# A change to a kernel

A Trainium2 kernel in Tile. Each change is traced through the code before it is run; then its result is given, and at the end why.

## The inputs

From the reference program:

~~~python
D_MODEL = 1024
BATCH = 1
SEQ = 1024
DEPTH = 2
N_MEM = 256
X_HEADS = 4
X_HEAD_DIM = 128
X_WIDTH = X_HEADS * X_HEAD_DIM
MLA_HEADS = 12
QK_NOPE = 128
QK_ROPE = 64
V_HEAD = 128
Q_LORA = 384
KV_LORA = 256
ROPE_THETA = 10000.0
MIX_WIDTH = MLA_HEADS * V_HEAD
INNER = MIX_WIDTH + X_WIDTH
RWKV_HEAD = 64
RWKV_HEADS = MIX_WIDTH // RWKV_HEAD
DECAY_LORA = 64
ICLR_LORA = 64
GN_EPS = 64e-5
NORM_EPS = 1e-6
Q_BLOCK = 128
N_MIXERS = 2
N_MLA = (DEPTH + 1) // 2
N_RWKV = DEPTH // 2
MLA_IN = Q_LORA + KV_LORA + QK_ROPE + X_WIDTH + INNER
RWKV_SHIFT = 3 * MIX_WIDTH + DECAY_LORA + ICLR_LORA
RWKV_IN = RWKV_SHIFT + X_WIDTH + INNER
kernel_name = 'hybrid_mla_rwkv7_memxattn_gated'
_first_inputs = setup_inputs
_narrow_inputs = setup_inputs
~~~

The reference program's inputs, by name, type and shape:

~~~text
x: float32 [1, 1024, 1024]
mem: float32 [1, 256, 1024]
positions: int32 [1, 1024]
norm_g: float32 [2, 1024]
mem_norm_g: float32 [2, 1024]
w_mem_kv: float32 [2, 1024, 1024]
w_in_mla: float32 [1, 1024, 3264]
mla_q_norm_g: float32 [1, 384]
mla_kv_norm_g: float32 [1, 256]
mla_w_uq: float32 [1, 384, 2304]
mla_w_ukv: float32 [1, 256, 3072]
w_in_rwkv: float32 [1, 1024, 7296]
rwkv_mu: float32 [1, 4736]
rwkv_w0: float32 [1, 1536]
rwkv_w2: float32 [1, 64, 1536]
rwkv_a0: float32 [1, 1536]
rwkv_a2: float32 [1, 64, 1536]
rwkv_k_k: float32 [1, 1536]
rwkv_k_a: float32 [1, 1536]
rwkv_r_k: float32 [1, 1536]
rwkv_gn_w: float32 [1, 1536]
rwkv_gn_b: float32 [1, 1536]
w_out: float32 [2, 2048, 1024]
final_g: float32 [1024]
~~~

## The kernel

This version passes the check below. Parts that the changes do not touch are left out, as marked.

~~~python
from contextlib import ExitStack
import numpy as np
import concourse.bass as bass
from concourse import mybir
F32 = mybir.dt.float32
F32R = mybir.dt.float32r
BF16 = mybir.dt.bfloat16
I32 = mybir.dt.int32
AF = mybir.ActivationFunctionType
ALU = mybir.AluOpType
AX = mybir.AxisListType
PSUM = bass.MemoryType.PSUM
DRAM = bass.MemoryType.DRAM
P = 128
T = 512
S = 1024
D = 1024
NH = 12
C0 = float(np.exp(-0.5))
S0 = (10, 10, 0)
B0 = 12
MH = (12, 13, 14, 15)
EG = 1
AHEAD = 5
OP = 88
PRE = 28
SC, NM = 11, 11
F0 = ((20, 4), (21, 4), (22, 4), (23, 8), (24, 14), (25, 10))
F1 = ((24, 1), (25, 12), (26, 18), (27, 6))
ATT_SCALE = float(192.0 ** -0.5)
MEM_SCALE = float(128.0 ** -0.5)
NEG = -1.0e30
EPS_N, EPS_G = 1e-6, 64e-5
NEWTON = 3
TWO_PI = 6.283185307179586
HALF_PI = 1.5707963267948966
RC1 = 6.28125
RC2 = float(np.float32(round((TWO_PI - RC1) * 2.0**21) / 2.0**21))
RC3 = float(np.float32(TWO_PI - RC1 - RC2))
CCOL, CONES, CI, CB, CAM, CU = 0, 8, 16, 144, 272, 528
NCST = CU + 256
PNG, PMG, PFG, PQG, PKVG, PMU, PW0 = 0, 16, 32, 40, 43, 45, 82
PA0, PKK, PKA, PRK, PGW, PGB = PW0 + 12, PW0 + 24, PW0 + 36, PW0 + 48, PW0 + 60, PW0 + 72
NPRM = PW0 + 84
def interleave(*gens):
    live = [[0, n, g] for g, n in gens]
    while live:
        it = min(live, key=lambda x: (x[0] + 1) / x[1])
        it[0] += 1
        if next(it[2], "end") == "end":
            live.remove(it)
class Build:
    def __init__(self, tc, A, st):
        self.tc, self.nc, self.A = tc, tc.nc, A
        self.n = 0
        pool = lambda name, bufs, **kw: st.enter_context(tc.tile_pool(name=name, bufs=bufs, **kw))
        self.const = pool("const", 1)
        self.wp = pool("w", 4)
        self.w2p = pool("w2", 1)
        self.ws = pool("ws", 4)
        self.smp = pool("sm", 4)
        self.heap = pool("heap", 54)
        self.heap2 = pool("heap2", 12)
        self.mmp = pool("mmp", 2, space=PSUM)
        self.dram = pool("dram", 1, space=DRAM)
        self.ysp = [None, None]
        dt = lambda s: self.dram.tile([P, T], F32, tag=s, name=s)
        self.mkd = [[dt(f"mk{l}{i}") for i in range(2)] for l in range(2)]
        self.mvd = [[dt(f"mv{l}{i}") for i in range(2)] for l in range(2)]
        self.carry = [self.dram.tile([P, P], F32, tag=f"cr{p}", name=f"cr{p}") for p in range(NH)]
        self.setup()
    def name(self, s):
        self.n += 1
        return f"{s}_{self.n}"
    def g(self, shape=(P, T), dt=F32, s="g"):
        return self.heap.tile(list(shape), dt, tag="g", name=self.name(s))
    def e(self, s, dt=F32):
        return self.heap2.tile([P, T], dt, tag="e", name=self.name(s))
    def c(self, shape, dt, s):
        return self.const.tile(list(shape), dt, tag=s, name=s)
    def setup(self):
        nc, A = self.nc, self.A
        self.cst = self.c([P, NCST], F32, "cst")
        self.prm = self.c([P, NPRM], F32, "prm")
        nc.sync.dma_start(self.prm[:], A["prm"])
        nc.sync.dma_start(self.cst[:, :CB], A["cst"][:, :CB])
        self.ident = self.cst[:, CI : CI + P]
        self.ones = self.cst[:, CONES : CONES + 2]
        self.bones = self.cst[:, CB : CB + P]
        self.col = lambda i: self.cst[:, CCOL + i : CCOL + i + 1]
        self.omu = self.c([P, 37], F32, "omu")
        nc.vector.tensor_scalar(self.omu[:], self.prm[:, PMU : PMU + 37], -1.0, 1.0, ALU.mult, ALU.add)
        self.oka = self.c([P, 12], F32, "oka")
        nc.vector.tensor_scalar(self.oka[:], self.prm[:, PKA : PKA + 12], -1.0, 1.0, ALU.mult, ALU.add)
    def pc(self, i):
        return self.prm[:, i : i + 1]
    def split(self, hi, lo, src):
        self.nc.scalar.copy(hi, src)
        self.nc.vector.tensor_sub(lo, src, hi.bitcast(F32))
    def split_scaled(self, src, scale, s):
        hi, lo = self.g(dt=F32R, s=s + "h"), self.g(dt=F32R, s=s + "l")
        self.nc.scalar.activation(hi[:], src, AF.Copy, scale=scale)
        self.nc.vector.scalar_tensor_tensor(lo[:], src, scale, hi[:].bitcast(F32), ALU.mult, ALU.subtract)
        return hi, lo
    def split_g(self, src, s):
        hi, lo = self.g(dt=F32R, s=s + "h"), self.g(dt=F32R, s=s + "l")
        self.split(hi[:], lo[:], src)
        return hi, lo
    def weights(self, src, cols=1024, shared=False):
        nc = self.nc
        res = []
        for c in range(0, cols, T):
            n = min(T, cols - c)
            raw = self.wp.tile([P, T], F32, tag="wr", name=self.name("wr"))
            hi = self.ws.tile([P, T], F32R, tag="wh", name=self.name("wh"))
            lo = self.ws.tile([P, T], F32R, tag="wl", name=self.name("wl"))
            nc.sync.dma_start(raw[:, :n], src[:, c : c + n])
            nc.scalar.copy(hi[:, :n], raw[:, :n])
            sub = nc.vector.tensor_sub if shared and len(res) % 2 else nc.gpsimd.tensor_sub
# ... lines 120 to 122 left out
    def mm3(self, ps, a, b, start, stop):
        mm = self.nc.tensor.matmul
        mm(ps, a[0], b[0], start=start, stop=False)
        mm(ps, a[0], b[1], start=False, stop=False)
        mm(ps, a[1], b[0], start=False, stop=stop)
    def mmt(self):
        return self.mmp.tile([P, T], F32, tag="mm", name=self.name("mm"))
    def gemm(self, ps, w, x, K, cw=128, begin=True, end=True):
        per = T // cw
        for k in range(K):
            hi, lo = w[k // per]
            o = (k % per) * cw
            self.mm3(ps, (hi[:, o : o + cw], lo[:, o : o + cw]), x[k], begin and k == 0, end and k == K - 1)
    def squares(self, acc, x, N=T):
        nc = self.nc
        if acc is None:
            acc = self.g(s="sqa")
            nc.scalar.activation(acc[:, :N], x, AF.Square)
        else:
            sq = self.g(s="sqb")
            nc.scalar.activation(sq[:, :N], x, AF.Square)
            nc.vector.tensor_add(acc[:, :N], acc[:, :N], sq[:, :N])
        return acc
    def rsqrt(self, q, n):
        V = self.nc.vector
        y, x, u = q[:, :n], q[:, 8 : 8 + n], q[:, 16 : 16 + n]
        V.tensor_scalar(y.bitcast(I32), x.bitcast(I32), 1, None, ALU.arith_shift_right)
        V.tensor_scalar(y.bitcast(I32), y.bitcast(I32), -1.0, float(0x5F3759DF), ALU.mult, ALU.add)
        for _ in range(NEWTON):
            V.tensor_mul(u, y, y)
            V.scalar_tensor_tensor(u, u, -0.5, x, ALU.mult, ALU.mult)
            V.scalar_tensor_tensor(y, u, 1.5, y, ALU.add, ALU.mult)
    def rstd_rows(self, acc, width, aux, N=T):
        nc = self.nc
        n = 2 * N // P
        ps = aux()
        for i in range(0, n, 2):
            nc.tensor.matmul(ps[:, i : i + 2], acc[:, i * 64 : i * 64 + P], self.ones, start=True, stop=True)
        q = self.smp.tile([P, 24], F32, tag="n", bufs=2, name=self.name("n"))
        nc.vector.tensor_scalar(q[:, 8 : 8 + n], ps[:, :n], 1.0 / width, EPS_N, ALU.mult, ALU.add)
        self.rsqrt(q, n)
        w = self.g(s="rw")
        nc.vector.tensor_copy(w[:, :N].rearrange("p (i t) -> p i t", t=P), q[:, 0:n:2].unsqueeze(2).broadcast_to([P, n // 2, P]))
        return w
    def rstd_spread(self, w, aux, N=T, out=None):
        ps = aux()
        for i in range(0, N, P):
            self.nc.tensor.transpose(ps[:, i : i + P], w[:, i : i + P], self.ident)
        r = out or self.g(s="rstd")
        self.nc.scalar.copy(r[:, :N], ps[:, :N])
        return r
    def rstd(self, acc, width, aux, N=T, out=None):
        return self.rstd_spread(self.rstd_rows(acc, width, aux, N), aux, N, out)
    def normed(self, x, gcol, r, N=T):
        t = self.g(s="nrm")
        self.nc.vector.scalar_tensor_tensor(t[:, :N], x, self.pc(gcol), r[:, :N], ALU.mult, ALU.mult)
        return t
    def mem_load(self, aux):
        nc, A = self.nc, self.A
        raw = []
        for i in range(4):
            t = self.g(s="memr")
            nc.sync.dma_start(t[:], A["memT"][:, i * T : (i + 1) * T])
            raw.append(t)
        half = lambda k: raw[k // 2][:, (k % 2) * 256 : (k % 2) * 256 + 256]
        acc = None
        for k in range(8):
            acc = self.squares(acc, half(k), 256)
        return half, self.rstd(acc, D, aux, 256)
# ... lines 192 to 204 left out
    def mem_kv(self, l, ms):
# ... lines 206 to 228 left out
        for i, t in enumerate(mk):
            nc.sync.dma_start(self.mkd[l][i][:].rearrange("p (h m) -> p h m", h=2), t[:])
        for i, t in enumerate(mv):
            nc.sync.dma_start(self.mvd[l][i][:], t[:])
    def softmax(self, segs, out=None):
        nc = self.nc
        sm = self.smp.tile([P, 8], F32, tag="sm", name=self.name("sm"))
# ... lines 236 to 243 left out
        if n > 1:
            nc.vector.tensor_tensor(out=sm[:, 2:3], in0=sm[:, 2:3], in1=sm[:, 3:4], op=ALU.add)
        nc.vector.reciprocal(sm[:, 4:5], sm[:, 2:3])
        for p, (ps, own) in zip(out, segs):
            nc.vector.tensor_scalar_mul(p[:, :own], p[:, :own], sm[:, 4:5])
        return out
    def mem_attn(self, l, h, q, s_tile, pt_tile, o_tile):
        nc = self.nc
        raw = self.g(s="mkr")
        nc.sync.dma_start(raw[:, :256], self.mkd[l][h // 2][:, h % 2 * 256 : h % 2 * 256 + 256])
        src = self.mvd[l][h // 2][:].rearrange("p (b c) -> p b c", b=2)[:, :, h % 2 * P : h % 2 * P + P]
        nc.sync.dma_start(raw[:, 256:].rearrange("p (b c) -> p b c", b=2), src)
        k = self.g(dt=F32R, s="mks")
        self.split(k[:, :256], k[:, 256:], raw[:, :256])
# ... lines 258 to 276 left out
    def out_proj(self, l, hf, xin, fin, ring, tile, groups=((12, 16), (0, 4), (4, 8), (8, 12)), direct=None, held=None, held_tiles=()):
        nc, A = self.nc, self.A
        xs, acc, ys, kept, last = [], None, {}, [], len(groups) - 1
        def load(g):
            raw = []
            for k in range(*groups[g]):
                t = direct(k) if direct else None
                if t is None:
                    t = self.g(s="yr")
                    nc.sync.dma_start(t[:], self.ysp[l][k][hf][:])
                raw.append(t)
            for k, t in zip(range(*groups[g]), raw):
                hi, lo = ring(s="yh", dt=F32R), ring(s="yl", dt=F32R)
                self.split(hi[:], lo[:], t[:])
                ys[k] = (hi[:], lo[:])
        for g, (k0, k1) in enumerate(groups):
# ... lines 293 to 297 left out
            for m in range(8):
                if g == 0:
                    xs.append(self.g(s="xr"))
                    nc.sync.dma_start(xs[m][:], xin(m, hf))
                begin, end, first = True, True, k0
                if hold:
# ... lines 304 to 327 left out
    def norm_split(self, xs, acc, gcol, aux, second=0):
        nc = self.nc
        w = self.rstd_rows(acc, D, aux)
        yield None
        yield None
        r = self.rstd_spread(w, aux)
        for k, x in enumerate(xs):
            nc.vector.scalar_tensor_tensor(x[:], x[:], self.pc(gcol + k), r[:], ALU.mult, ALU.mult)
            hi, lo = ((self.e if k < second else self.g)(s=s, dt=F32R) for s in ("xnh", "xnl"))
            self.split(hi[:], lo[:], x[:])
            yield hi[:], lo[:]
    def layer0(self, ahead):
        nc, A, tc = self.nc, self.A, self.tc
        with ExitStack() as st:
            pool = lambda name, bufs, **kw: st.enter_context(tc.tile_pool(name=name, bufs=bufs, **kw))
# ... lines 343 to 346 left out
            b_tile = lambda: psb.tile([P, T], F32, tag="b", name=self.name("b"))
            t_tile = lambda: pst.tile([P, T], F32, tag="pt", name=self.name("pt"))
            o_tile = lambda: pso.tile([P, T], F32, tag="po", name=self.name("po"))
            tl = lambda shape, dt, s: lp.tile(list(shape), dt, tag=s, name=s)
            xn, rx = [], []
            def load_x(hf):
                raws = [self.g(s="x") for _ in range(8)]
                for k, t in enumerate(raws):
                    nc.sync.dma_start(t[:], A["xT"][k * P : k * P + P, hf * T : hf * T + T])
                yield
                acc, xs = None, []
# ... lines 358 to 371 left out
            def proj(i, hfs=(0, 1)):
                w = self.weights(A["wu0"][i])
                res = []
                for hf in hfs:
                    ps = self.mmt()
                    self.gemm(ps[:], w, xn[hf], 8)
                    t = self.e("u")
                    nc.vector.tensor_mul(t[:], ps[:], rx[hf][:])
                    res.append(t)
                return res
            raw = [[None] * 6 for _ in range(2)]
            def low(hf):
                for i in range(6):
                    w = opening.pop() if opening else self.weights(A["wu0"][i])
                    ps = self.mmt()
                    self.gemm(ps[:], w, xn[hf], 8)
                    t = raw[hf][i] = self.e("c")
                    nc.scalar.copy(t[:], ps[:])
                    nc.vector.tensor_mul(t[:], t[:], rx[hf][:])
                    yield
            def lora(i0, n, gcol, hf, alloc):
                acc = None
                for t in raw[hf][i0 : i0 + n]:
                    acc = self.squares(acc, t[:])
                r = self.rstd(acc, n * P, b_tile)
                res = []
                for i, t in enumerate(raw[hf][i0 : i0 + n]):
                    nc.vector.scalar_tensor_tensor(t[:], t[:], self.pc(gcol + i), r[:], ALU.mult, ALU.mult)
                    hi, lo = (alloc(f"c{x}{i0 + i}{hf}") for x in "hl")
                    self.split(hi[:], lo[:], t[:])
                    res.append((hi[:], lo[:]))
                return res
            cos, sin = tl([P, S], F32, "cos"), tl([P, S], F32, "sin")
            def tables(hf):
                pi = self.heap.tile([P, T], I32, tag="g", name=self.name("pos"))
                nc.sync.dma_start(pi[:], A["pos"][:, hf * T : hf * T + T].broadcast_to([P, T]))
                ang, n = self.g(s="ang"), self.g(s="rn")
                nc.vector.tensor_copy(ang[:], pi[:])
                nc.vector.tensor_scalar_mul(ang[:], ang[:], self.col(0))
                nc.vector.tensor_scalar_mul(n[:], ang[:], 1.0 / TWO_PI)
                ni = self.heap.tile([P, T], I32, tag="g", name=self.name("ni"))
                nc.vector.tensor_copy(ni[:], n[:])
                nc.vector.tensor_copy(n[:], ni[:])
                for rc in (RC1, RC2, RC3):
                    nc.vector.scalar_tensor_tensor(ang[:], n[:], -rc, ang[:], ALU.mult, ALU.add)
                for sg in (1.0, -1.0):
                    nc.vector.tensor_scalar(n[:], ang[:], sg, TWO_PI / 2, ALU.mult, ALU.is_gt)
                    nc.vector.scalar_tensor_tensor(ang[:], n[:], -sg * TWO_PI, ang[:], ALU.mult, ALU.add)
                nc.vector.tensor_scalar(ang[:], ang[:], 3.1415925, -3.1415925, ALU.min, ALU.max)
                sl = slice(hf * T, hf * T + T)
                nc.scalar.activation(sin[:, sl], ang[:], AF.Sin)
                nc.vector.tensor_scalar_mul(sin[:, sl], sin[:, sl], self.col(4))
                nc.vector.scalar_tensor_tensor(n[:], ang[:], -1.0, ang[:], ALU.mult, ALU.max)
                nc.scalar.activation(cos[:, sl], n[:], AF.Sin, bias=self.col(3), scale=-1.0)
            def rope(q, hf):
                sl = slice(hf * T, hf * T + T)
                sw, t = self.g(s="rs"), self.g(s="rt")
                for b in range(4):
                    nc.sync.dma_start(sw[32 * b : 32 * b + 32, :], q[32 * (b ^ 1) : 32 * (b ^ 1) + 32, :])
                nc.vector.tensor_mul(t[:], q[:], cos[:, sl])
                nc.gpsimd.tensor_mul(sw[:], sw[:], sin[:, sl])
                nc.vector.tensor_add(t[:], t[:], sw[:])
                return t
            idb, msk = tl([P, P], BF16, "idb"), tl([P, P], BF16, "msk")
            self.ysp[0] = [[self.dram.tile([P, T], F32, tag=f"y0_{k}_{hf}", name=f"y0_{k}_{hf}") for hf in range(2)] for k in range(16)]
            gsp = [[self.dram.tile([P, T], F32, tag=f"g0_{k}_{hf}", name=f"g0_{k}_{hf}") for hf in range(2)] for k in range(16)]
            cq, ckv, kr = [], [], []
            def lows(hf):
                cq.append(lora(0, 3, PQG, hf, lambda s: tl([P, T], F32R, s)))
                yield
                ckv.append(lora(3, 2, PKVG, hf, lambda s: self.g(dt=F32R, s=s)))
                yield
                kr.append((tl([P, T], F32R, f"krh{hf}"), self.g(dt=F32R, s="krl")))
                self.split(kr[hf][0][:], kr[hf][1][:], rope(raw[hf][5], hf)[:])
                yield
            opening = [self.weights(A["wu0"][0])]
            for _ in load_x(0):
                pass
            later = load_x(1)
            next(later)
            steps = low(0)
            next(steps)
            next(steps)
            nc.sync.dma_start(self.cst[:, CB:], A["cst"][:, CB:])
            nc.vector.tensor_copy(idb[:], self.ident)
            nc.gpsimd.memset(msk[:], 0.0)
# ... lines 458 to 461 left out
            def gate(m):
                res = proj(10 + m)
                for t in res:
                    nc.scalar.activation(t[:], t[:], AF.Silu)
                return res
            def mem_heads():
                for h in range(4):
# ... lines 469 to 472 left out
                    for hf in range(2):
                        q = (qs[hf][0][:], qs[hf][1][:])
                        po = self.mem_attn(0, h, q, b_tile, t_tile, o_tile)
                        y = self.g(s="y")
                        nc.vector.tensor_mul(y[:], po[:], gates[hf][:])
                        nc.sync.dma_start(self.ysp[0][12 + h][hf][:], y[:])
                        yield
            def gates():
                for m in range(12):
                    for hf, t in enumerate(gate(m)):
                        nc.sync.dma_start(gsp[m][hf][:], t[:])
                    yield
            tables(0)
# ... lines 486 to 488 left out
            def memory():
                mem.extend(self.mem_load(b_tile))
                ms.append(self.mem_norm(0, *mem))
                yield
                tables(1)
                yield
# ... lines 495 to 502 left out
            heads = [dict() for _ in range(NH)]
            def project(h):
                hp, hd = h // 2, heads[h]
                rot = []
                if h % 2 == 0:
                    w = self.weights(A["wuq"][12 + hp], 384)
                    hd["qr"], heads[h + 1]["qr"] = [], []
                    for hf in range(2):
                        ps = self.mmt()
                        self.gemm(ps[:], w, cq[hf], 3)
                        q = self.g(s="rq")
                        nc.scalar.activation(q[:], ps[:], AF.Copy, scale=ATT_SCALE)
                        rot.append(rope(q, hf))
                        yield
                hd["qn"], hd["kn"] = [], []
                w = self.weights(A["wuq"][h], 384)
                for hf in range(2):
                    ps = self.mmt()
                    self.gemm(ps[:], w, cq[hf], 3)
                    hd["qn"].append(self.split_scaled(ps[:], ATT_SCALE, "qn"))
                    yield
                w = self.weights(A["wkn"][h], 256)
                for hf in range(2):
                    ps = self.mmt()
                    self.gemm(ps[:], w, ckv[hf], 2)
                    hd["kn"].append(self.split_g(ps[:], "kn"))
                    yield
                for t in rot:
                    a, b = self.g(dt=F32R, s="qsa"), self.g(dt=F32R, s="qsb")
                    nc.scalar.copy(a[0:64, :], t[0:64, :])
                    nc.scalar.copy(b[64:128, :], t[64:128, :])
                    nc.gpsimd.tensor_sub(a[64:128, :], t[0:64, :], a[0:64, :].bitcast(F32))
                    nc.gpsimd.tensor_sub(b[0:64, :], t[64:128, :], b[64:128, :].bitcast(F32))
                    hd["qr"].append(a)
                    heads[h + 1]["qr"].append(b)
                if h % 2 == 0:
                    w = self.weights(A["wv"][hp], 512)[0]
                    hd["v"] = heads[h + 1]["v"] = []
                    for tb in range(4):
                        ps = self.mmt()
                        for j in range(2):
                            t0 = (tb % 2 * 2 + j) * P
                            for k in range(2):
                                c = ckv[tb // 2][k]
                                self.mm3(
                                    ps[:, j * 256 : j * 256 + 256],
                                    (c[0][:, t0 : t0 + P], c[1][:, t0 : t0 + P]),
                                    (w[0][:, k * 256 : k * 256 + 256], w[1][:, k * 256 : k * 256 + 256]),
                                    k == 0,
                                    k == 1,
                                )
                        hd["v"].append(self.split_g(ps[:], "v"))
                        yield
            def scores(h, gq):
                hd = heads[h]
                hf, nk = gq // 2, (gq + 1) * 256
                mm = nc.tensor.matmul
                res = []
                for j in range(2):
                    q0 = gq % 2 * 256 + j * P
                    own = nk - (1 - j) * P
                    qh, ql = (x[:, q0 : q0 + P] for x in hd["qn"][hf])
                    qs = hd["qr"][hf][:, q0 : q0 + P]
                    segs = []
                    for kh in range((nk + T - 1) // T):
                        k0 = kh * T
                        full = min(T, nk - k0)
                        n = min(T, max(own - k0, 256))
                        kn = hd["kn"][kh]
                        ps = b_tile()
                        o = ps[:, :n]
                        mm(o, qh, kn[0][:, :n], start=True, stop=False)
                        mm(o, qh, kn[1][:, :n], start=False, stop=False)
                        mm(o, ql, kn[0][:, :n], start=False, stop=False)
                        mm(o, qs, kr[kh][0][:, :n], start=False, stop=False)
                        last = k0 + full == nk
                        mm(o, qs, kr[kh][1][:, :n], start=False, stop=not last)
                        if last:
                            mm(ps[:, own - k0 - P : own - k0], idb[:], msk[:], start=False, stop=True)
                        segs.append((ps, min(T, own - k0)))
                    res.append(self.softmax(segs, [self.e("p") for _ in segs]))
                return res
            def values(h, gq, pr):
                hd = heads[h]
                nk = (gq + 1) * 256
                if gq % 2 == 0:
                    hd["gt"], hd["y"] = self.g(s="gt"), self.g(s="y")
                    nc.sync.dma_start(hd["gt"][:], gsp[h][gq // 2][:])
                po = o_tile()
                def products(kb2, hl, diag):
                    for i in range(2):
                        kb = kb2 * 2 + i
                        v = hd["v"][kb // 2]
                        o, c = (kb % 2) * 256 + h % 2 * P, (i ^ diag) * 256
                        self.mm3(
                            po[:, :256],
                            (v[0][:, o : o + P], v[1][:, o : o + P]),
                            (hl[0][:, c : c + 256], hl[1][:, c : c + 256]),
                            kb == 0,
                            kb == nk // P - 1,
                        )
                behind = None
                for kb2 in range(nk // 256):
                    pt, diag = t_tile(), int(kb2 == gq)
                    for i in range(2):
                        for j in range(2):
                            o, kb = (i ^ diag) * 256 + j * P, kb2 * 2 + i
                            if diag and o == 0:
                                continue
                            src = pr[j][kb // 4][:, kb % 4 * P : kb % 4 * P + P]
                            nc.tensor.transpose(pt[:, o : o + P], src, self.ident)
                    hl = self.g(dt=F32R, s="pth"), self.g(dt=F32R, s="ptl")
                    if diag:
                        for t in hl:
                            nc.gpsimd.memset(t[:, :P].bitcast(F32), 0.0)
                    z = diag * P
                    self.split(hl[0][:, z:], hl[1][:, z:], pt[:, z:])
                    if behind:
                        products(*behind)
                    behind = kb2, hl, diag
                products(*behind)
                sl = slice(gq % 2 * 256, gq % 2 * 256 + 256)
                nc.vector.tensor_mul(hd["y"][:, sl], po[:, :256], hd["gt"][:, sl])
                if gq % 2 == 1:
                    nc.sync.dma_start(self.ysp[0][h][gq // 2][:], hd["y"][:])
            def attend():
                tasks = [(h, gq) for h in range(NH) for gq in range(4)]
                ahead = 2
                prs = [scores(*t) for t in tasks[:ahead]]
                for i, t in enumerate(tasks):
                    if i + ahead < len(tasks):
                        prs.append(scores(*tasks[i + ahead]))
                    yield
                    values(*t, prs[i])
                    yield
            for _ in project(0):
                pass
            for _ in project(1):
                pass
            att = attend()
            for h in range(NH):
                nxt = project(h + 2) if h + 2 < NH else iter(())
                for i in range(8):
                    if h * 8 + i == OP:
                        ahead()
                    next(att)
                    next(nxt, None)
                for _ in nxt:
                    pass
    def layer1(self, x1, first, second):
        nc, A, tc = self.nc, self.A, self.tc
        with ExitStack() as st:
            pool = lambda name, bufs, **kw: st.enter_context(tc.tile_pool(name=name, bufs=bufs, **kw))
            lp = pool("l1", 1)
            ip = pool("l1i", 1)
            psa = pool("l1a", 2, space=PSUM)
            psb = pool("l1b", 1, space=PSUM)
            psc = pool("l1c", 1, space=PSUM)
            psx = pool("l1x", 1, space=PSUM)
            psy = pool("l1y", 1, space=PSUM)
            a_tile = lambda: psa.tile([P, T], F32, tag="a", name=self.name("a"))
            b_tile = lambda: psb.tile([P, T], F32, tag="b", name=self.name("b"))
            c_tile = lambda: psc.tile([P, T], F32, tag="c", name=self.name("c"))
            y_tile = lambda: psy.tile([P, T], F32, tag="y", name=self.name("y"))
            x_tile = lambda: psx.tile([P, T], F32, tag="x", name=self.name("mm"))
            tl = lambda shape, dt, s: lp.tile(list(shape), dt, tag=s, name=s)
            rmask = tl([P, T], BF16, "rmask")
            nc.gpsimd.memset(rmask[:], 1.0)
            nc.gpsimd.memset(rmask[:].rearrange("p (c t) -> p c t", t=64)[:, :, 0:1], 0.0)
            prev = tl([P, 37], F32, "prev")
            nc.vector.memset(prev[:], 0.0)
            ARs = [tl([P, 8, 256], F32, f"AR{i}") for i in range(3)]
            XTs = [tl([P, 8, 64], F32, f"XT{i}") for i in range(2)]
            U2 = tl([P, 4, P], F32, "U2")
            for t in ARs + XTs + [U2]:
                nc.gpsimd.memset(t[:], 0.0)
            self.ysp[1] = [[self.dram.tile([P, T], F32, tag=f"y1_{k}_{hf}", name=f"y1_{k}_{hf}") for hf in range(2)] for k in range(16)]
            am = self.cst[:, CAM : CAM + 256]
            env = dict(rmask=rmask, am=am, ip=ip, a_tile=a_tile, b_tile=b_tile, c_tile=c_tile, y_tile=y_tile)
            xns, twa = [None, None], [tl([P, T], F32R, f"twa{i}") for i in range(2)]
            items = [dict(AR=ARs[i % 3], XT=XTs[i % 2], U2=U2, p=i % NH, hf=i // NH, twa=twa) for i in range(2 * NH)]
            def proj(i, hf, tile=self.mmt):
                w = self.weights(A["wu1"][i])
                ps = tile()
                self.gemm(ps[:], w, xns[hf], 8)
                return ps
            def shifted(i, hf):
                ps = proj(i, hf)
                t = self.g(s="u")
                nc.scalar.activation(t[:], ps[:], AF.Copy, scale=self.omu[:, i : i + 1])
                mu = self.pc(PMU + i)
                nc.vector.scalar_tensor_tensor(t[:, 1:], ps[:, : T - 1], mu, t[:, 1:], ALU.mult, ALU.add)
                pv = prev[:, i : i + 1]
                nc.vector.scalar_tensor_tensor(t[:, 0:1], pv, mu, t[:, 0:1], ALU.mult, ALU.add)
                if hf == 0:
                    nc.vector.tensor_copy(pv, ps[:, T - 1 :])
                return t
            def begin(hf):
                def load(k):
                    t = self.g(s="x1")
                    nc.sync.dma_start(t[:], x1(k, 1))
                    return t
                xs = first[0][0] if hf == 0 else map(load, range(8))
                xns[hf] = []
                for x in self.norm_split(xs, first[hf][1], PNG + 8, a_tile, 6 * hf):
                    if x:
                        xns[hf].append(x)
                    yield
            def low_rank(hf):
                wa, (tw, ta) = shifted(36, hf), twa
                nc.scalar.activation(wa[0:64, :], wa[0:64, :], AF.Tanh)
                nc.scalar.copy(tw[0:64, :], wa[0:64, :])
                nc.scalar.copy(ta[64:128, :], wa[64:128, :])
                nc.vector.tensor_sub(tw[64:128, :], wa[0:64, :], tw[0:64, :].bitcast(F32))
                nc.vector.tensor_sub(ta[0:64, :], wa[64:128, :], ta[64:128, :].bitcast(F32))
            def gate(m, hf, tile=self.mmt):
                ps = proj(41 + m, hf, tile)
                sg = self.g(s="sg")
                nc.scalar.activation(sg[:], ps[:], AF.Sigmoid)
                nc.vector.tensor_mul(sg[:], ps[:], sg[:])
                return sg
            def gated(m, hf, mix, sg):
                nc.vector.tensor_mul(sg[:], mix, sg[:])
                nc.sync.dma_start(self.ysp[1][m][hf][:], sg[:])
            def project(i):
                d = items[i]
                for j, n in enumerate("rkv"):
                    d[n] = shifted(12 * j + d["p"], d["hf"])
                    yield
            def early_gates(*its):
                for i in its:
                    items[i]["sg"] = gate(items[i]["p"], items[i]["hf"])
                    yield
            def scan(i):
                d = items[i]
                if "sg" not in d:
                    d["sg"] = gate(d["p"], d["hf"])
                    yield
                yield from self.scan(d, env)
                yield
            def norm(i):
                d = items[i]
                yield from self.norm(d, env)
                nc.sync.dma_start(self.ysp[1][d["p"]][d["hf"]][:], d["sg"][:])
                yield
            def mem_head(h, hf):
                ps = proj(37 + h, hf, x_tile)
                q = self.split_scaled(ps[:], MEM_SCALE, "qm")
                yield
                sg = gate(12 + h, hf, x_tile)
                yield
                po = self.mem_attn(1, h, (q[0][:], q[1][:]), a_tile, a_tile, x_tile)
                gated(12 + h, hf, po[:], sg)
            def finish(hf):
                res = [[], None]
                def fin(m, t, acc):
                    res[0].append(t)
                    res[1] = acc
                tile = lambda: (self.mmt if now[0] >= N else x_tile)()
                if hf == 0:
                    yield from self.out_proj(1, hf, x1, fin, self.g, tile)
                else:
                    groups = ((12, 16), (0, 4), (4, 8), (8, 10), (10, 11), (11, 12))
                    direct = lambda k: items[NH + k]["sg"] if 8 <= k < 12 else None
                    tiles = (self.mmt, self.mmt, x_tile, a_tile, a_tile, b_tile)
                    rest = iter((c_tile, y_tile))
                    turn = lambda: next(rest)() if now[0] > N + 3 else tile()
                    yield from self.out_proj(1, hf, x1, fin, self.e, turn, groups, direct, 3, tiles)
                w = self.rstd_rows(res[1], D, self.mmt)
                yield
                yield
                r = self.rstd_spread(w, self.mmt)
                for m, x in enumerate(res[0]):
                    nc.vector.scalar_tensor_tensor(x[:], x[:], self.pc(PFG + m), r[:], ALU.mult, ALU.mult)
                    nc.sync.dma_start(A["out"][m * P : m * P + P, hf * T : hf * T + T], x[:])
                    yield
                yield
            def part(gen, n):
                for _ in range(n):
                    next(gen, None)
                    yield
            N, now = 2 * NH, [0]
            stages = [(project, 4), (lambda i: self.prep(items[i], env), 18), (lambda i: self.invert(items[i], env), 13), (scan, SC), (norm, NM)]
            extra = {}
            add = lambda step, gen, n: extra.setdefault(step, []).append((gen, n + 1))
            for step, n in enumerate(S0):
                add(step, part(second, n), n)
            halves = [finish(0), finish(1)]
            for h in range(4):
                add(8 + h, mem_head(h, 0), 3)
                add(MH[h], mem_head(h, 1), 3)
            add(NH - 1, early_gates(9, 10, 11), 3)
            if EG:
                add(N - 1, early_gates(21, 22, 23), 3)
            for step, n in F0:
                add(step, part(halves[0], n), n)
            for step, n in F1:
                add(step, part(halves[1], n), n)
            interleave((part(second, B0), B0), (begin(0), 10))
            low_rank(0)
            other = begin(1)
            add(NH - 1, part(other, 8), 8)
            for step in range(N + 4):
                now[0] = step
                if step == NH:
                    for _ in other:
                        pass
                gens = []
                for i, (f, n) in reversed(list(enumerate(stages))):
                    if 0 <= step - i < N:
                        gens.append((f(step - i), n))
                interleave(*gens, *extra.get(step, []))
                if step == NH:
                    low_rank(1)
            now[0] = N + 4
            for g in halves:
                for _ in g:
                    pass
    def prep(self, d, env):
        p, r, k, v, AR = (d[x] for x in ("p", "r", "k", "v", "AR"))
        twa = d["twa"]
        rmask, am, a_tile = (env[x] for x in ("rmask", "am", "a_tile"))
        nc = self.nc
        mm = nc.tensor.matmul
        V, G, ACT = nc.vector, nc.gpsimd, nc.scalar
        ck = lambda t: t[:].rearrange("p (c t) -> p c t", t=64)
        w2, wh, wl = (self.w2p.tile([P, 256], dt, tag=s, name=self.name(s)) for s, dt in (("w2", F32), ("w2h", F32R), ("w2l", F32R)))
        nc.sync.dma_start(w2[:], self.A["w2a2"][p])
        ACT.copy(wh[:], w2[:])
        G.tensor_sub(wl[:], w2[:], wh[:].bitcast(F32))
        sig, a = self.g(s="sig"), self.g(s="a")
        for j, (t, bias) in enumerate(((sig, PW0), (a, PA0))):
            ps = a_tile()
            mm(ps[:], wh[:, j * P : j * P + P], twa[j][:], start=True, stop=False)
            mm(ps[:], wl[:, j * P : j * P + P], twa[j][:], start=False, stop=True)
            ACT.activation(t[:], ps[:], AF.Sigmoid, bias=self.pc(bias + p))
        yield
        sq = self.g(s="sq")
        ACT.activation(sq[:], k[:], AF.Square, scale=self.pc(PKK + p))
        ps = a_tile()
        for i in range(4):
            mm(ps[:, 2 * i : 2 * i + 2], sq[:, i * P : i * P + P], self.bones[:, 32:96:32], start=True, stop=True)
        n = self.smp.tile([P, 24], F32, tag="n", bufs=2, name=self.name("n"))
        V.tensor_scalar_max(n[:, 8:16], ps[:, 0:8], 1e-24)
        self.rsqrt(n, 8)
        V.tensor_copy(sq[:].rearrange("p (i v) -> p i v", v=64), n[:, 0:8].unsqueeze(2).broadcast_to([P, 8, 64]))
        ps = a_tile()
        for i in range(4):
            nc.tensor.transpose(ps[:, i * P : i * P + P], sq[:, i * P : i * P + P], self.ident)
        yield
        kk = sq
        V.scalar_tensor_tensor(kk[:], k[:], self.pc(PKK + p), ps[:], ALU.mult, ALU.mult)
        rk = self.g(s="rk")
        V.tensor_scalar(rk[:], a[:], self.pc(PKA + p), self.oka[:, p : p + 1], ALU.mult, ALU.add)
        V.tensor_mul(k[:], rk[:], k[:])
        G.tensor_mul(a[:], a[:], kk[:])
        yield
        V.scalar_tensor_tensor(rk[:], r[:], self.pc(PRK + p), k[:], ALU.mult, ALU.mult)
        L, Dm, Dx = self.g(s="L"), self.g(s="Dm"), sig
        V.tensor_tensor_scan(L[:], rmask[:], sig[:], 0.0, ALU.mult, ALU.add)
        mid = ck(L)[:, :, 31:32]
        V.tensor_tensor(out=ck(Dm), in0=ck(L), in1=mid.broadcast_to([P, 8, 64]), op=ALU.subtract)
        V.tensor_sub(Dx[:], Dm[:], sig[:])
        f = self.smp.tile([P, 16], F32, tag="f", name=self.name("f"))
        dend = ck(Dm)[:, :, 63:64].rearrange("p c o -> p (c o)")
        lmid = mid.rearrange("p c o -> p (c o)")
        V.tensor_tensor(out=f[:, 0:7], in0=dend[:, 0:7], in1=lmid[:, 1:8], op=ALU.add)
        V.tensor_copy(f[:, 7:8], dend[:, 7:8])
        V.tensor_copy(f[:, 8:9], lmid[:, 0:1])
# ... lines 872 to 880 left out
        BK = [self.g([P, 4, P], s="BK") for _ in range(2)]
        SAV, BKT, AM = [], [], []
        for hd in range(2):
            rows, c0 = slice(hd * 64, hd * 64 + 64), hd * 64
            V.scalar_tensor_tensor(AR[rows, :, c0 : c0 + 64], ck(kk)[rows], -1.0, ck(Dx)[rows], ALU.mult, ALU.mult)
            V.tensor_mul(AR[rows, :, 128 + c0 : 128 + c0 + 64], ck(r)[rows], ck(L)[rows])
        for i in range(2):
            cs = slice(i * 4, i * 4 + 4)
            V.tensor_mul(BK[i][:, :, 0:64], ck(a)[:, cs], ck(Dm)[:, cs])
            V.tensor_mul(BK[i][:, :, 64:128], ck(k)[:, cs], ck(Dm)[:, cs])
# ... lines 891 to 920 left out
        sysd = self.dram.tile([2, 16, 32, 32], F32, tag=f"sys{p % 2}", name=self.name("sysd"))
        inv = self.g([P, 16, 32], s="inv")
        A21 = inv[0:32]
        for b in range(2):
            for i in range(4):
                src = AM[i][32 * b : 32 * b + 32, :, 0:128].rearrange("p c (h t) -> p c h t", h=2)
                dst = sysd[b, 4 * i : 4 * i + 4].rearrange("(c h) r t -> r c h t", h=2)
                for c in range(2):
                    nc.sync.dma_start(dst[:, c], src[:, c, :, 32 * b : 32 * b + 32])
        for i in range(4):
            src = AM[i][0:32, :, 0:128].rearrange("p c (h t) -> p c h t", h=2)
            ACT.copy(A21[:, 4 * i : 4 * i + 4, :].rearrange("p (c h) t -> p c h t", h=2), src[:, :, :, 32:64])
        d.update(f=f, SAV=SAV, BKT=BKT, AM=AM, bonus=bonus, inv=inv, sysd=sysd)
    def invert(self, d, env):
        XT, U2, inv, sysd = (d[x] for x in ("XT", "U2", "inv", "sysd"))
        A21 = inv[0:32]
        ip, b_tile = env["ip"], env["b_tile"]
        nc = self.nc
        mm = nc.tensor.matmul
        V, G, ACT = nc.vector, nc.gpsimd, nc.scalar
        As = ip.tile([P, 32, 32], F32, tag="As", name=self.name("As"))
        nc.sync.dma_start(
            As[:].rearrange("p a b -> p (a b)"),
            sysd[:].rearrange("b s r t -> (b s) (r t)").unsqueeze(1).broadcast_to([32, 4, 1024]),
        )
        U = ip.tile([P, 32, 8], F32, tag="U", name=self.name("U"))
        tmp = ip.tile([P, 32, 8], F32, tag="tmp", name=self.name("tmp"))
        E = V
        E.tensor_copy(U[:].rearrange("p a b -> p (a b)"), self.cst[:, CU : CU + 256])
        for u in range(31, 0, -1):
# ... lines 951 to 957 left out
            )
            E.tensor_tensor(out=U[:, 0:u, i0:8], in0=U[:, 0:u, i0:8], in1=tmp[:, 0:u, 0:n], op=ALU.add)
        yield
        Uc = [inv[32:64], inv[64:96]]
# ... lines 962 to 973 left out
        for q in range(4):
# ... lines 975 to 977 left out
            )
        for hd in range(2):
            r0 = hd * 64
            for b in range(2):
                V.tensor_copy(
                    XT[r0 + 32 * b : r0 + 32 * b + 32, :, 32 * b : 32 * b + 32],
                    Uc[b].rearrange("p (c h) t -> p c h t", h=2)[:, :, hd, :],
                )
        ps = b_tile()
# ... lines 987 to 1000 left out
        for g4 in range(4):
            mm(ps[0:32, g4 * P : g4 * P + P], M1[:, g4, :], U2[:, g4, :], start=True, stop=True)
        for hd in range(2):
            src = ps[0:32, :].rearrange("p (c h t) -> p c h t", h=2, t=32)
            ACT.copy(XT[hd * 64 : hd * 64 + 32, :, 32:64], src[:, :, hd, :])
    def scan(self, d, env):
        p, hf, AR, XT, f, SAV, BKT, AM = (d[x] for x in ("p", "hf", "AR", "XT", "f", "SAV", "BKT", "AM"))
        c_tile, y_tile = env["c_tile"], env["y_tile"]
        nc = self.nc
        mm = nc.tensor.matmul
        V, G, ACT = nc.vector, nc.gpsimd, nc.scalar
        ck = lambda t: t[:].rearrange("p (c t) -> p c t", t=64)
        S0 = self.g([P, 4, P], s="S0")
        cur = S0[:, 0, :]
        if hf == 1:
            nc.sync.dma_start(cur, self.carry[p][:])
            V.tensor_scalar_mul(cur, cur, f[:, 8:9])
        Y = self.g([P, 4, P], s="yT")
        for i in range(2):
            py = y_tile()
            for j in range(4):
# ... lines 1022 to 1028 left out
                gm = self.smp.tile([P, P], F32, tag="gm", bufs=2, name=self.name("gm"))
# ... lines 1030 to 1043 left out
                else:
                    sc = self.smp.tile([P, P], F32, tag="sc", bufs=3, name=self.name("sc"))
                    ACT.activation(sc[:], cur, AF.Copy, scale=fc)
                    V.scalar_tensor_tensor(new, pn[:, :P], fc, sc[:], ALU.mult, ALU.add)
                cur = new
                if c == 7 and hf == 0:
                    nc.sync.dma_start(self.carry[p][:], cur)
                yield
            src = py[:].rearrange("p (a c f) -> p a c f", a=2, c=2)
            for b in range(2):
                for hd in range(2):
                    ACT.copy(
                        Y[b * 64 : b * 64 + 64, 2 * i : 2 * i + 2, hd * 64 : hd * 64 + 64],
                        src[hd * 64 : hd * 64 + 64, :, b, hd * 64 : hd * 64 + 64],
                    )
        d["Y"] = Y
    def norm(self, d, env):
        p, bonus, Y, sg, y_tile = d["p"], d["bonus"], d["Y"], d["sg"], env["y_tile"]
        nc = self.nc
        V, G, ACT = nc.vector, nc.gpsimd, nc.scalar
        yg = Y[:].rearrange("p i (h v) -> p (i h) v", h=2)
        m = self.smp.tile([P, 24], F32, tag="m", bufs=2, name=self.name("m"))
        wide = lambda x: x.unsqueeze(2).broadcast_to([P, 8, 64])
        V.tensor_reduce(m[:, 0:8], yg, AX.X, ALU.add)
        V.scalar_tensor_tensor(yg, wide(m[:, 0:8]), -1.0 / 64, yg, ALU.mult, ALU.add)
        ys = self.g([P, 8, 64], s="ys")
        ACT.activation(ys[:], yg, AF.Square)
        V.tensor_reduce(m[:, 8:16], ys[:], AX.X, ALU.add)
        V.tensor_scalar(m[:, 8:16], m[:, 8:16], 1.0 / 64, EPS_G, ALU.mult, ALU.add)
        self.rsqrt(m, 8)
        yield
# ... lines 1075 to 1077 left out
        for i in range(4):
            nc.tensor.transpose(ps[:, i * P : i * P + P], Y[:, i, :], self.ident)
        V.scalar_tensor_tensor(bonus[:], ps[:], self.pc(PGW + p), bonus[:], ALU.mult, ALU.add)
        V.scalar_tensor_tensor(sg[:], bonus[:], self.pc(PGB + p), sg[:], ALU.add, ALU.mult)
def trunk(tc, A):
    with ExitStack() as st:
        b = Build(tc, A, st)
        nc = b.nc
        x1d = [[b.dram.tile([P, T], F32, tag=f"x1_{m}_{hf}", name=f"x1_{m}_{hf}") for hf in range(2)] for m in range(8)]
        xT = lambda m, hf: A["xT"][m * P : m * P + P, hf * T : hf * T + T]
        x1 = lambda m, hf: x1d[m][hf][:]
        first = [[[], None], [[], None]]
        def keep(hf):
            def fin(m, t, acc):
                nc.sync.dma_start(x1(m, hf), t[:])
                first[hf][0].append(t)
                first[hf][1] = acc
            return fin
        halves = [b.out_proj(0, hf, xT, keep(hf), (b.g, b.e)[hf], b.mmt) for hf in range(2)]
        b.layer0(lambda: next(halves[0]))
        for i, _ in enumerate(halves[0]):
            if i == PRE:
                next(halves[1])
        b.layer1(x1, first, halves[1])
def host_constants():
# ... lines 1103 to 1118 left out
    c[:, CCOL] = np.tile(freq, 4)
# ... lines 1120 to 1122 left out
def layout(inp):
    a = {k: np.asarray(v) for k, v in inp.items()}
    con = np.ascontiguousarray
    def blocks(w, cw=128):
        K, N = w.shape[0] // P, w.shape[1] // cw
        return con(w.reshape(K, P, N, cw).transpose(2, 1, 0, 3).reshape(N, P, K * cw))
# ... lines 1129 to 1157 left out
def kernel(**inputs):
# ... lines 1159 to 1163 left out
    for name, a in layout(inputs).items():
        key = f"in_{name}_dram"
        arrays[key] = a
        aps[name] = nc.dram_tensor(key, a.shape, mybir.dt.from_np(a.dtype), kind="ExternalInput").ap()
    aps["out"] = nc.dram_tensor("out_0_dram", (D, S), F32, kind="ExternalOutput").ap()
# ... lines 1169 to 1173 left out
~~~

## The check

Each version is built for the chip and then run in the instruction-level simulator with its race detector on. The run must end, and the outputs must be finite and agree with the reference within bounds. A version can fail by a data race, a semaphore race, a deadlock, NaN or inf, wrong values, a read of memory that it has not written, or a refusal by the build. The simulator fills memory that was never written with NaN and refuses most reads of bytes that still belong to an earlier tile. Tile gives a tile its slot at its first write; tiles of one tag take their slots in the order in which the code first writes them, while other ready work may be reordered; a deadlock over slots is found when the kernel is built.

## Change 1, to the kernel above

~~~diff
--- before.py
+++ after.py
@@ -22,9 +22,10 @@
 MH = (12, 13, 14, 15)
 EG = 1
 AHEAD = 5
+MG = (8, 9, 10, 11)
 OP = 88
 PRE = 28
-SC, NM = 11, 11
+ST = (4, 18, 13, 11, 11)
 F0 = ((20, 4), (21, 4), (22, 4), (23, 8), (24, 14), (25, 10))
 F1 = ((24, 1), (25, 12), (26, 18), (27, 6))
 ATT_SCALE = float(192.0 ** -0.5)
@@ -620,11 +621,13 @@
                     if behind:
                         products(*behind)
                     behind = kb2, hl, diag
-                products(*behind)
-                sl = slice(gq % 2 * 256, gq % 2 * 256 + 256)
-                nc.vector.tensor_mul(hd["y"][:, sl], po[:, :256], hd["gt"][:, sl])
-                if gq % 2 == 1:
-                    nc.sync.dma_start(self.ysp[0][h][gq // 2][:], hd["y"][:])
+                def finish():
+                    products(*behind)
+                    sl = slice(gq % 2 * 256, gq % 2 * 256 + 256)
+                    nc.vector.tensor_mul(hd["y"][:, sl], po[:, :256], hd["gt"][:, sl])
+                    if gq % 2 == 1:
+                        nc.sync.dma_start(self.ysp[0][h][gq // 2][:], hd["y"][:])
+                return finish
             def attend():
                 tasks = [(h, gq) for h in range(NH) for gq in range(4)]
                 ahead = 2
@@ -632,9 +635,13 @@
                 for i, t in enumerate(tasks):
                     if i + ahead < len(tasks):
                         prs.append(scores(*tasks[i + ahead]))
-                    yield
-                    values(*t, prs[i])
-                    yield
+                    if i:
+                        finish()
+                    yield
+                    finish = values(*t, prs[i])
+                    yield
+                finish()
+                yield
             for _ in project(0):
                 pass
             for _ in project(1):
@@ -649,6 +656,8 @@
                     next(nxt, None)
                 for _ in nxt:
                     pass
+            for _ in att:
+                pass
     def layer1(self, x1, first, second):
         nc, A, tc = self.nc, self.A, self.tc
         with ExitStack() as st:
@@ -782,14 +791,14 @@
                     next(gen, None)
                     yield
             N, now = 2 * NH, [0]
-            stages = [(project, 4), (lambda i: self.prep(items[i], env), 18), (lambda i: self.invert(items[i], env), 13), (scan, SC), (norm, NM)]
+            stages = [(project, ST[0]), (lambda i: self.prep(items[i], env), ST[1]), (lambda i: self.invert(items[i], env), ST[2]), (scan, ST[3]), (norm, ST[4])]
             extra = {}
             add = lambda step, gen, n: extra.setdefault(step, []).append((gen, n + 1))
             for step, n in enumerate(S0):
                 add(step, part(second, n), n)
             halves = [finish(0), finish(1)]
             for h in range(4):
-                add(8 + h, mem_head(h, 0), 3)
+                add(MG[h], mem_head(h, 0), 3)
                 add(MH[h], mem_head(h, 1), 3)
             add(NH - 1, early_gates(9, 10, 11), 3)
             if EG:
~~~

### Trace

1. The diff, in order.
   - Constants: `MG = (8, 9, 10, 11)` is added, and `SC, NM = 11, 11` becomes `ST = (4, 18, 13, 11, 11)`.
   - `values`: the last `products(*behind)`, the multiply by `gt` and the store to `ysp[0]` move into a returned closure `finish`. This touches the `po` bank, `hl` and `gt`/`y` in tag "g".
   - `attend`: `finish()` for task i-1 runs after `scores(i+2)`, and one `finish(); yield` is added at the end.
   - The end of layer0 gains `for _ in att: pass`.
   - layer1: `stages` reads `ST[...]`, and `mem_head(h, 0)` goes to step `MG[h]`.

2. Constants. `ST` gives 4, 18, 13, 11, 11, the same numbers as before. `MG[h]` equals `8 + h` for h = 0..3. `SC` and `NM` have no other printed use. The layer1 interleave is unchanged.

3. Names. Does `finish` in `attend` get read before it is bound? At i = 0, `if i:` is false, and `finish = values(*t, prs[i])` follows. At i = 1 it holds task 0's closure. Each call to `values` makes its own `po`, `behind`, `gq`, `hd` and `products`, and the closure reads those of its own call. `behind` keeps the last (kb2, hl, diag), since the `for` loop has ended. The `finish` in layer1 lives in another function. Closed.

4. Trip count. There are 48 tasks with two yields each, which makes 96, and the loop does 12 x 8 = 96 `next(att)` calls. The 96th stops after `values(11, 3)`, so task 47's closure is still pending. `for _ in att` then runs `finish()`, which issues the last products and the store to `ysp[0][11][1]`. `out_proj`'s head-11 group is loaded from trunk after layer0 returns. The only earlier call is the single `next(halves[0])` at h = 11, i = 0; its first group is (12, 16), and those tiles were stored by `mem_heads`. How far that call runs lies in left-out lines. If it also loads (0, 4), heads 0..3 were finished long before.

5. Reassigned dictionary entries. `hd["gt"]` and `hd["y"]` are set in `values` when gq is even. Could a pending closure see the next pair? Task (h,1) is pending until `finish()` in the iteration of (h,2), which comes before `values(h,2)` replaces the entries. (h,3) uses head h's own dictionary while head h+1 has another. (h,0) writes columns 0:256 of y and (h,1) writes 256:512; the store comes after both. Each y is fully written before its DMA reads it.

6. The `po` bank. For gq = 0, `nk // 256` = 1 and no product is issued inside `values`; all of them come in the closure, with kb = 0 starting and kb = 1 stopping. For gq = 3 (nk = 1024), kb 0..5 are issued in `values`, while 6 and 7 come in the closure after the scores of another task. Those scores write `b_tile` banks and the projections write `mmt` banks, so no `start` lands in `po`'s bank between. The Trainium skill's PSUM page confines the clearing of written-bits to the bank that the matmul writes. The next `po` is first written in `values(i)`, after the closure of i-1 has issued its reading multiply. One slot is therefore enough whatever `pso`'s left-out size is.

7. The `pt` banks. `self.split(hl[0]..., pt[:, z:])` stays inside `values`, so `pt` is released without the closure. Its reads are not moved. No t slot waits on a deferred product.

8. Tag "e", 12 slots. Does deferral keep the `p` tiles alive? Once `softmax` in `scores` has finished them, they are read only by `nc.tensor.transpose(pt..., src, ...)` in `values`, which is not deferred. At `scores(h,3)`, tasks gq 1, 2, 3 hold 2 + 4 + 4 = 10. At `scores(h+1,0)`, gq 2, 3, 0 hold 4 + 4 + 2 = 10. At `scores(h+1,1)`, gq 3, 0, 1 hold 8. All are within 12, as before.

9. Tag "g", 54 slots. This is the real danger: `hl`, and for odd gq also `gt` and `y`, now survive a project piece. Persistent: `krl` 2 and `ckv` 8, so 10.
   - End of even h, after its two leftover v blocks: v for two pairs 16. Head h+1 has had scores gq 0 and 1, so qn[0] and qr[0] are dead, leaving 2 + 4 + 1 = 7. Head h+2 holds qn 4, kn 4, qr 2, and head h+3 holds qr 2, so 12. The sum is 45. The deferred `hl` 2, `gt` and `y` bring it to 49.
   - Odd head H = h+1, i = 0: `finish()` frees four; project adds qn for half 0, giving 47.
   - i = 1: `values(H,0)` adds `gt` and `hl` 2; then project adds qn for half 1 while `hl` is held: 52. `y` gets its slot only at its first write, now in the closure. Counted at once, it makes 53.

10. Continue at i = 2. `scores(H,3)` is issued first and ends head H's last 7 query and key tiles; then `finish()` writes y and frees `hl`. That gives 53 - 7 - 2 = 44, and kn adds 2. At i = 3, `values(H,1)` peaks with four `hl`: 46 + 4 = 50; the closure keeps 2 while kn for half 1 adds 2, again 50. At i = 5, `values(H,2)`: 10 + 16 + 10 + 10 = 46, plus `gt`, `y` and four `hl` = 52. That peak lies inside `values` and is not increased. All fit in 54.

11. Start of the next even head: 10, both v pairs 16, heads 7 and 10, and the deferred 4, so 47. `finish()` frees four and the old pair's v 8, leaving 35 before `rope` adds its temporaries. At h = 11, i = 0, `ahead()` meets `krl` 2, v 8, head 11's 7 and the deferred 4: 21. The old code had the same 17 there and reached 21 in `values(11,0)` beside the loaded group. Short-lived tiles inside left-out `out_proj` lines would meet four more, with about 30 free for a four-block load (4 raw, 8 split).

12. Wait cycle? Closure products wait for the split of `pt` on ScalarE and VectorE, both issued earlier. Scores between them wait for earlier softmax reads of `b_tile`, also earlier in code. Neither depends on the closure. The added work contains no new first write in tag "g" except `y`, counted above. Tile orders the moved product, multiply and store by their tile accesses.

13. Weighing. No operand, shape or arithmetic changes; only placement does. The riskiest new lifetime is `hl` across the projection of odd heads, at 53 of 54, closed by `scores(H,3)` being issued before the next kn tiles. The final store is closed by `for _ in att`. The forecast is a pass, with residual doubt over left-out uses of tag "g".

Verdict before the run: it passes the check (chance of passing: 90 in 100).

### Result

The version passed the check.

## Why change 1 passed

A near version produced NaN or inf:

~~~text
NonfiniteError: y0_11_1_164 has 65536 nan elements, 100%
~~~

From that version to this one:

~~~diff
--- before.py
+++ after.py
@@ -657,4 +657,6 @@
                 for _ in nxt:
                     pass
+            for _ in att:
+                pass
     def layer1(self, x1, first, second):
         nc, A, tc = self.nc, self.A, self.tc
~~~

`attend` now calls the closure of a task one iteration late, under `if i: finish()`, so after the last iteration the closure of task (11, 3) is still pending. It holds the stopping `products(*behind)`, the multiply into the right half of `hd["y"]` and the only store to `self.ysp[0][11][1]`. The driver makes 12 x 8 = 96 `next(att)` calls, and 48 tasks with two yields each use all 96. The last call stops at the yield after `values(11, 3)`. The `finish()` behind it is reached only through `for _ in att: pass`.

The near version lacks just that loop. Its message names `y0_11_1_164` with 65536 NaN elements, 100%. That is the whole [128, 512] DRAM tile of head 11, half 1, which nothing wrote. The store covers the full tile and sits inside the closure, so the earlier closure of (11, 2), which fills columns 0:256 of `y`, does not help. With the loop the store is issued before `trunk` resumes `halves[0]`. The deciding rule comes from the code, that a suspended generator issues nothing past its yield, and from the checker's NaN fill.

The longer lifetimes also fit: tag "g" reaches 53 of 54 by a count of the printed lines.

On a chip. No chip run of this version is shown, and a pass in the simulator leaves that open.

The trace in hindsight. The forecast was right. Step 4 decided it: 96 yields against 96 calls, with task 47's closure left for `for _ in att`, which is what the near version's message shows. The recount of step 8 gives 10, 10 and 8 of 12. Steps 9 and 10 recount to 45, 49, 53, 44, 50 and 52, with `y` included early. Step 11 recounts to 47, 35 and 21. One sentence of step 6 is not true for gq = 0: there `values` issues no product, so `po` is first written in that task's own closure. That is still later than the closure of i-1, so the step's conclusion stands. Step 4 on how far the first `next(halves[0])` runs, and step 11 on temporaries in `out_proj`, rested on left-out lines. The pass settles that neither breaks this build or its simulated run. Step 6 did not need the left-out size of `pso`.

To carry over. When the tail of a generator's task is deferred into a closure called one iteration later, count the yields against the driver's `next` calls, and check that the last closure, with its store, is issued before the stored tile is read.
